# A change to a kernel

A Trainium2 kernel in raw Bass. Each change is traced through the code before it is run; then its result is given, and at the end why.

## The inputs

From the reference program:

~~~python
D_MODEL = 1024
BATCH = 1
SEQ = 512
DEPTH = 1
DEC_BATCH = 8
DEC_SEQ = 1
PAST_LEN = 4096
PAGE_SIZE = 128
D_A = D_MODEL
D_B = D_MODEL
N_MEM = 256
N_XHEADS = 4
D_XHEAD = D_MODEL // N_XHEADS
D_X = N_XHEADS * D_XHEAD
N_BRANCH = 3
K_A = 3
K_B = 31
D_FF = -(-8 * D_MODEL // (3 * 256)) * 256
SPLIT_SIZES = (D_A, D_A, D_A, D_B, D_B, D_X, N_BRANCH * D_MODEL)
D_IN = sum(SPLIT_SIZES)
EPS = 1e-6
kernel_name = "gated_branch_conv_xattn_decoder_step"
_drawn_inputs = setup_inputs
def setup_inputs(seed: int = 0) -> dict:
    key = jax.random.key(seed)
    ks = jax.random.split(key, 32)
    f32 = jnp.float32
    def nrm(k, shape, scale):
        return jax.random.normal(k, shape, f32) * scale
    def gain(k, shape):
        return 1.0 + 0.05 * jax.random.normal(k, shape, f32)
    L = DEPTH
    return {
        "x_prompt": nrm(ks[0], (BATCH, SEQ, D_MODEL), 1.0),
        "x_sample": nrm(ks[1], (DEC_BATCH, DEC_SEQ, D_MODEL), 1.0),
        "mem_prompt": nrm(ks[2], (BATCH, N_MEM, D_MODEL), 1.0),
        "cache_mem_k": nrm(ks[3], (L, DEC_BATCH, N_MEM, N_XHEADS, D_XHEAD), 1.0),
        "cache_mem_v": nrm(ks[4], (L, DEC_BATCH, N_MEM, N_XHEADS, D_XHEAD), 1.0),
        "state_conv_a": nrm(ks[5], (L, DEC_BATCH, K_A - 1, D_A), 1.0),
        "state_conv_b": nrm(ks[6], (L, DEC_BATCH, K_B - 1, D_B), 1.0),
        "norm_mix": gain(ks[7], (L, D_MODEL)),
        "w_in": nrm(ks[8], (L, D_MODEL, D_IN), D_MODEL ** -0.5),
        "b_gate": nrm(ks[9], (L, N_BRANCH * D_MODEL), 0.1),
        "conv_a_w": nrm(ks[10], (L, K_A, D_A), K_A ** -0.5),
        "w_out_a": nrm(ks[11], (L, D_A, D_MODEL), D_A ** -0.5),
        "conv_b_w": nrm(ks[12], (L, K_B, D_B), K_B ** -0.5),
        "conv_b_bias": nrm(ks[13], (L, D_B), 0.1),
        "ln_b_g": gain(ks[14], (L, D_B)),
        "ln_b_b": nrm(ks[15], (L, D_B), 0.1),
        "w_out_b": nrm(ks[16], (L, D_B, D_MODEL), D_B ** -0.5),
        "norm_mem": gain(ks[17], (L, D_MODEL)),
        "w_k": nrm(ks[18], (L, D_MODEL, N_XHEADS, D_XHEAD), D_MODEL ** -0.5),
        "w_v": nrm(ks[19], (L, D_MODEL, N_XHEADS, D_XHEAD), D_MODEL ** -0.5),
        "w_out_x": nrm(ks[20], (L, D_X, D_MODEL), D_X ** -0.5),
        "w_o": nrm(ks[21], (L, D_MODEL, D_MODEL), D_MODEL ** -0.5),
        "norm_ffn": gain(ks[22], (L, D_MODEL)),
        "w_ff_gate": nrm(ks[23], (L, D_MODEL, D_FF), D_MODEL ** -0.5),
        "w_ff_up": nrm(ks[24], (L, D_MODEL, D_FF), D_MODEL ** -0.5),
        "w_ff_down": nrm(ks[25], (L, D_FF, D_MODEL), D_FF ** -0.5),
        "norm_final": gain(ks[26], (D_MODEL,)),
    }
def setup_inputs(seed=0):
    import zlib
    import numpy as np
    out = dict(_drawn_inputs(seed))
    spreads = {}
    factors = {'ln_b_g': 3.178}
    for name, (base, spread) in spreads.items():
        noise = np.random.default_rng([zlib.crc32(name.encode()), seed]).standard_normal(out[name].shape)
        drawn = base * np.exp(spread * noise) if base else spread * noise
        out[name] = __import__('jax').numpy.asarray(drawn.astype(out[name].dtype))
    for name, factor in factors.items():
        out[name] = (out[name] * factor).astype(out[name].dtype)
    return out
~~~

## The kernel

This version passes the check below. Parts that the changes do not touch are left out, as marked.

~~~python
from contextlib import ExitStack
import numpy as np
import concourse.bass as bass
from concourse import mybir
P = 128
D = 1024
KT = D // P
TP, TS = 512, 8
TOK = TP + TS
HALF = TOK // 2
N_MEM, NH, DH = 256, 4, 256
K_A, K_B = 3, 31
D_FF = 2816
FT = D_FF // P
CW = 256
HK = KT // 2
EPS = 1e-6
BATCHES = ((0, 2), (2, 4), (4, 7))
# ... lines 19 to 24 stand in the diff
    0, 1, 2, 5, 8, 39, 40, 41, 42, 43)
C_KV, C_B, C_Q, C_CX, C_X, C_BA, C_A, C_GB, C_OB, C_WO, C_F, C_D, C_END = (
    0, 8, 16, 20, 28, 36, 40, 48, 52, 56, 60, 82, 94)
def number_uses():
    T, n = {}, 0
    def use(name, count=1):
        nonlocal n
        T[name] = n
        n += count
# ... lines 34 to 41 left out
    for h in range(NH):
# ... lines 43 to 45 left out
        use(f"q{h}1")
        if h == 0:
# ... lines 48 to 65 stand in the diff
    use("a", 16)
    use("gb", 10)
# ... lines 68 to 76 left out
def decoder_step(nc, x_prompt, x_sample, mem_prompt, cache_mem_k, cache_mem_v, state_conv_a,
# ... lines 78 to 82 left out
    ALU, ACT, AX = mybir.AluOpType, mybir.ActivationFunctionType, mybir.AxisListType
    T = number_uses()
    def chunks(w):
        return w.rearrange("(k p) n -> p k n", p=P)
    win = chunks(w_in[0])
    wk = chunks(w_k[0].rearrange("d h e -> d (h e)"))
# ... lines 89 to 101 stand in the diff
    def align(off):
        return -(-off // 32) * 32
    def at(name, shape, dt, off):
        size = 4 * int(np.prod(shape[1:]))
        used[name] = off + size
        return nc.alloc_sbuf_tensor_at(name, shape, dt, offset=base + off)
# ... lines 108 to 110 left out
    ACTV = KT * TOK
# ... lines 112 to 114 left out
    o_mg = align(o_ub + 4 * (KT + 1) * SLOT)
    o_h = o_mg + 4 * ACTV
# ... lines 117 to 124 left out
    xn = [part(b, 0) for b in (big_h, big_l)]
    br = [part(b, 1) for b in (big_h, big_l)]
# ... lines 127 to 132 left out
    o_p2h, o_p2l = o_bh + 8 * ACTV, o_bl + 8 * ACTV
# ... lines 134 to 140 left out
    ubyb = at("ubyb", [P, KT + 1, SLOT], f32, o_ub)
    merged = at("merged", [P, KT, TOK], f32, o_mg)
    yA = at("yA", [P, KT, TOK], f32, o_h)
    sgB = at("sgB", [P, KT, TOK], f32, o_h)
    h_sb = at("h_sb", [P, KT, TOK], f32, o_h)
    stage = [at(f"stage{n}", [P, D], f32, o_ub + 4 * D * n if n < 8 else o_h + 4 * D * (n - 6))
             for n in range(10)]
    prow = at("prow", [R_ALL, D], f32, o_h)
# ... lines 149 to 157 stand in the diff
    ys_st = at("ys_st", [TS, D], f32, o_ub + 16 * D)
    gfin = at("gfin", [P, D], f32, o_ub + 20 * D)
    junk = at("junk", [P, D], f32, o_ub + 24 * D)
    o = o_sm
    sg = at("sg", [P, 2, SG], f32, o)
    p_f = at("p_f", [P, 4, N_MEM], f32, o)
# ... lines 164 to 170 stand in the diff
    prm = at("prm", [P, KT, R_ALL], f32, o)
    o += 4 * KT * R_ALL
    ysb = at("ysb", [P, KT, TS], f32, o)
    o += 4 * KT * TS
    ysa = at("ysa", [P, KT, TS], f32, o)
# ... lines 176 to 188 stand in the diff
    o += 32
    st = at("st", [P, 64], f32, o)
    o += 256
    ss, rs_, mx, nb, rsum, rrec = (st[:, a:b] for a, b in ((0, 8), (8, 16), (16, 20), (20, 24), (24, 28), (28, 32)))
    mx32, nb32, rsum32, rrec32 = (st[0:NH * TS, 32 + n:33 + n] for n in range(4))
    ssy, rfin, t_ = st[:, 36:51], st[:, 51:56], st[:, 56:64]
    assert base + o <= nc.sbuf_usable_end, (base + o, nc.sbuf_usable_end)
    junk_norm = at("junk_norm", [P, D], f32, o_bh + 4 * (ACTV + KT * N_MEM))
    def flat(t):
        return t[:, :, :].rearrange("p a b -> p (a b)")
    prm_f, ubyb_f, merged_f, yA_f = flat(prm), flat(ubyb), flat(merged), flat(yA)
    def param(tile, row):
        if isinstance(tile, int):
            return prm[:, tile, row:row + 1]
        return prm_f[:, bass.ds(tile * R_ALL + row, 1)]
    ctx = ExitStack()
    with ctx:
        acc = [ctx.enter_context(nc.psum_tensor(f"acc{n}", [P, 2, 512], f32)) for n in range(4)]
        def sem(name):
            return ctx.enter_context(nc.semaphore(name))
        acc_done = sem("acc_done")
        acc_read = sem("acc_read")
# ... lines 211 to 218 left out
        ident_made = sem("ident_made")
# ... lines 220 to 236 left out
        at_hi = sem("at_hi")
        at_exp = sem("at_exp")
# ... lines 239 to 246 stand in the diff
        cv_step = sem("cv_step")
        cs_step = sem("cs_step")
        c_copied = sem("c_copied")
        u_used = sem("u_used")
        ca_step = sem("ca_step")
        v_hi = sem("v_hi")
# ... lines 253 to 256 left out
        a_sig = sem("a_sig")
        a_step = sem("a_step")
        gb_sig = sem("gb_sig")
        ln_step = sem("ln_step")
# ... lines 261 to 289 left out
        def halves(use):
            return acc[use % 4][:, :, 0:HALF]
# ... lines 292 to 297 left out
        def two(ap):
            return ap.rearrange("p (h t) -> p h t", h=2)
        def f(ap):
            return ap.bitcast(f32)
        @block.sync
        def _(sp):
# ... lines 304 to 359 left out
            sp.wait_ge(stored, 16 * 2)
            for s in range(2):
                sp.wait_ge(kv_stored[s], 16 * 4)
            sp.wait_ge(ubo_stored, 32)
            sp.wait_ge(uao_stored, 32)
            sp.wait_ge(y_out, 16 * 5)
        @block.gpsimd
        def _(pool):
            nc.gpsimd.memset(ident[:, :], 0.0).then_inc(ident_made, 1)
            nc.gpsimd.memset(ones[:, 0:4], 1.0 / D).then_inc(const_made, 1)
            nc.gpsimd.memset(ones[:, 4:8], EPS).then_inc(const_made, 1)
            nc.gpsimd.memset(st[:, :], 1.0).then_inc(stats_clear, 1)
# ... lines 372 to 379 stand in the diff
                    pool.wait_ge(w_hi, 2 * c + s + 1)
                    nc.gpsimd.tensor_tensor(w_l[:, c % 2, ks, :], w_raw[:, c % 2, ks, :], f(w_h[:, c % 2, ks, :]),
                                            ALU.subtract).then_inc(kv_w_lo, 1)
            for c in range(C_B, C_END):
                pool.wait_ge(w_neg, c - C_B + 1)
                pool.dma_start(w_l[:, c % 2, :, :].rearrange("p k n -> p (k n)"),
                               w_raw[:, c % 2, :, :].rearrange("p k n -> p (k n)"),
                               accum_op=ALU.add).then_inc(w_rest[c % 2], 16)
        @block.scalar
        def _(act):
            def done(use):
                act.wait_ge(acc_done, use + 1)
            def hi_part(slot, negative=True):
                for s in range(2):
                    ks = slice(s * HK, (s + 1) * HK)
                    nc.scalar.activation(w_h[:, slot, ks, :], w_raw[:, slot, ks, :], ACT.Copy).then_inc(w_hi, 1)
# ... lines 396 to 398 left out
            def split(c, slot, last_use=None):
                act.wait_ge(w_loaded[slot], (c // 2 + 1) * 16)
                if last_use is not None:
                    done(last_use)
                hi_part(slot, c >= C_B)
# ... lines 404 to 468 left out
            def probs_t(h):
                use = T[f"pt{h}"]
                done(use)
                nc.scalar.activation(pt_hl[0][:, :, :], acc[use % 4][:, :, :], ACT.Copy).then_inc(at_hi, 1)
            def out_t(h):
                use = T[f"o{h}"]
                done(use)
                nc.scalar.activation(br[0][:, 2 * h:2 * h + 2, 0:TP], acc[use % 4][:, :, :], ACT.Copy) \
                    .then_inc(at_hi, 1)
            for s in range(2):
                act.wait_ge(kv_stored[s], 16 * 4)
            def q_part(h, j):
# ... lines 481 to 484 left out
                nc.scalar.activation(two(q_hl[0][:, j, :]), halves(use), ACT.Copy).then_inc(q_hi, 1)
            for h in range(NH):
                split(C_Q + h + 1, (h + 1) % 2, T["b"] + 15 if h == 0 else T[f"q{h - 1}1"])
# ... lines 488 to 491 left out
                if h == 0:
                    act.wait_ge(acc_read, T["btail"] + 1)
                    act.dma_start(conv_b_prompt[0, 0], ubo[0:PAD, :]).then_inc(ubo_stored, 16)
# ... lines 495 to 505 stand in the diff
                if h == 0:
                    act.wait_ge(ubo_stored, 32)
                act.wait_ge(at_max, h + 1)
                for t in range(4):
                    nc.scalar.activation(p_f[:, t, :], acc[use % 4][:, t // 2, (t % 2) * N_MEM:(t % 2 + 1) * N_MEM],
# ... lines 511 to 555 stand in the diff
                        u0 = i * 8 + (t0 + 4 * p)
                        split_in_loop(i, 4, c0, 2 * p + 1, u0 - 1)
                        for j in range(2):
                            done(u0 + j)
                            act.wait_ge(acc_read, u0)
                            nc.scalar.activation(two(sg[:, j, 2:SG]), halves(t0 + 4 * p + j), ACT.Sigmoid,
                                                 bias=param(i * 4 + (2 * p + j), row)).then_inc(sig, 1)
                        split_in_loop(i, 4, c0, 2 * p + 2, u0 + 1)
            act.wait_ge(u_used, 1 + KT)
            gate_stage(T["x"], C_X, R_BG + BR_X, x_sig)
            for n in range(KT):
# ... lines 567 to 569 left out
                nc.scalar.activation(br[0][:, n, :], yA[:, n, :], ACT.Copy).then_inc(ba_hi, 1)
# ... lines 571 to 574 left out
            def gate_b(n, use):
# ... lines 576 to 580 left out
                nc.scalar.activation(two(sgB[:, n, :]), halves(use), ACT.Sigmoid,
                                     bias=prm[:, n, R_BG + BR_B:R_BG + BR_B + 1]).then_inc(gb_sig, 1)
# ... lines 583 to 697 left out
        def _(dve):
            V = nc.vector
            def done(use):
                dve.wait_ge(acc_done, use + 1)
# ... lines 702 to 734 left out
            V.tensor_copy(prm[:, :, :], blocks(T["param"], R_ALL)).then_inc(acc_read, 1)
# ... lines 736 to 800 left out
            def conv(tile, steps):
                y = ubyb_f[:, bass.ds(tile * SLOT, TP)]
                for k in steps:
                    if not isinstance(tile, int) or tile or k:
                        dve.wait_ge(cv_step, tile * K_B + min(k, K_B))
                    if k == K_B:
                        V.scalar_tensor_tensor(
                            ubyb_f[:, bass.ds(tile * SLOT + TP, TS)], ubyb_f[:, bass.ds(tile * SLOT + (SLOT + PAD + TP), TS)],
                            param(tile, R_CB + K_B - 1), flat(ysb)[:, bass.ds(tile * TS, TS)], ALU.mult, ALU.add) \
                            .then_inc(cs_step, 1)
                        continue
                    u = ubyb_f[:, bass.ds(tile * SLOT + (SLOT + k), TP)]
                    w = param(tile, R_CB + k)
                    if k == 0:
                        ins = V.tensor_scalar(y, u, w, param(tile, R_CBIAS), ALU.mult, ALU.add)
                    else:
                        ins = V.scalar_tensor_tensor(y, u, w, y, ALU.mult, ALU.add)
                    ins.then_inc(cv_step, 1)
# ... lines 819 to 821 left out
            for i in range(2):
                for p in range(2):
# ... lines 824 to 834 left out
                    for j in range(2):
                        n = 4 * i + 2 * p + j
                        done(u0 + 2 + j)
                        V.tensor_tensor(two(ubyb[:, n + 1, PAD:SLOT]), halves(u0 + 2 + j), two(sg[:, j, 2:SG]),
                                        ALU.mult).then_inc(acc_read, 1 if j else 3)
# ... lines 840 to 842 left out
            def lo_part(use, dst, src, release=1):
                nonlocal hi_count
                hi_count += 1
                done(use)
                dve.wait_ge(at_hi, hi_count)
                ins = V.tensor_tensor(dst[1], src, f(dst[0]), ALU.subtract)
                if release:
                    ins.then_inc(acc_read, release)
            def q_lo(h, j):
# ... lines 852 to 858 stand in the diff
                use = T[f"pt{h}"]
                lo_part(use, [q[:, :, :] for q in pt_hl], acc[use % 4][:, :, :], release)
# ... lines 861 to 878 stand in the diff
                scores = acc[use % 4][:, :, :].rearrange("p b (t m) -> p (b t) m", m=N_MEM)
                V.reduce_max(mx[:, :], scores, AX.X).then_inc(at_step, 1)
                dve.wait_ge(at_step, 2 * h + 1)
                V.tensor_scalar(nb[:, :], mx[:, :], -(DH ** -0.5), None, ALU.mult).then_inc(at_max, 1)
            def normalise(h, release):
                dve.wait_ge(at_exp, 4 * h + 4)
                V.reciprocal(rrec[:, :], rsum[:, :]).then_inc(at_step, 1)
                dve.wait_ge(at_step, 2 * h + 2)
                V.tensor_tensor(p_f[:, :, :], p_f[:, :, :],
                                rrec[:, :].rearrange("p (t m) -> p t m", m=1).broadcast_to([P, 4, N_MEM]),
                                ALU.mult).then_inc(acc_read, release)
            taps = (0, 14, 20, 25, 25)
            for h in range(NH):
# ... lines 892 to 894 left out
                if h:
                    probs_lo(h - 1)
                conv(2, range(taps[h], taps[h + 1]) if h else range(3, 8))
                q_lo(h, 1)
                if h == 0:
# ... lines 900 to 902 left out
                    conv(0, [K_B])
# ... lines 904 to 976 stand in the diff
                        dst = merged_f[:, bass.ds(i * (4 * TOK) + (2 * p + j) * TOK, TOK)]
# ... lines 978 to 984 stand in the diff
            dve.wait_ge(u_used, 1 + KT)
            for n in range(KT):
                done(T["ba"] + n)
                V.tensor_tensor(two(yA[:, n, :]), halves(T["ba"] + n), two(yA[:, n, :]), ALU.mult) \
# ... lines 989 to 1017 stand in the diff
                V.memset(mx[:, n // 2:n // 2 + 1], 0.0).then_inc(acc_read, 2)
            done(gb)
            for k in range(KT):
                ins = V.tensor_tensor(two(ubyb[:, k, 0:TOK]), two(ubyb[:, k, 0:TOK]), halves(gb), ALU.subtract)
                ins.then_inc(ln_sub, 1)
            dve.wait_ge(ln_sq, 1)
            V.tensor_copy(total, sg[:, 0, 0:TOK]).then_inc(acc_read, 1)
            dve.wait_ge(acc_read, gb + 1)
            for k in range(1, KT):
                dve.wait_ge(ln_sq, k + 1)
                V.tensor_tensor(total, total, sg[:, k % 2, 0:TOK], ALU.add).then_inc(ln_acc, 1)
# ... lines 1029 to 1033 left out
            V.reciprocal(sg[:, 1, 0:TOK], sg[:, 1, 0:TOK]).then_inc(acc_read, 1)
            dve.wait_ge(acc_read, gb + 6)
            def affine(k):
                V.scalar_tensor_tensor(ubyb[:, k, 0:TOK], ubyb[:, k, 0:TOK], param(k, R_LNG), sg[:, 1, 0:TOK],
                                       ALU.mult, ALU.mult).then_inc(z_aff, 1)
# ... lines 1039 to 1139 left out
        def _(pe):
            M = nc.tensor
            def free(use):
                if not isinstance(use, int) or use >= 4:
                    pe.wait_ge(acc_read, use - 3)
            def flip(out, src):
                rows = src.shape[0]
                return M.transpose(out, src, ident[0:rows, 0:rows])
# ... lines 1148 to 1172 left out
            def tile_lo(slot, j, use, x, k_at=0, ks=KT, stop=True, loaded=None):
# ... lines 1174 to 1177 left out
                for k in range(ks):
                    for b in range(2):
                        last = M.matmul(out[:, b, 0:HALF], w_l[:, slot, k, cols],
# ... lines 1181 to 1183 left out
            def tile(slot, j, use, x, c=None, beside=None):
                tile_hi(slot, j, use, x, first_half=c if c is None else (lambda s: 2 * c + s + 1), beside=beside)
                return tile_lo(slot, j, use, x, loaded=c)
            def chunk(c, slot, use, static, x, ready=None):
                def halves_of(s):
                    if isinstance(c, int):
                        return c * 2 + (s + 1)
                    return c[0] * (2 * c[1]) + (2 * c[2] + s + 1)
                for j in range(2):
                    free(use + j)
                    tile_hi(slot, j, static + j, x, ready=None if j else ready,
# ... lines 1195 to 1201 stand in the diff
                pe.wait_ge(row_scaled, n + 1)
                flip8(T["mem"] + n, stage[n], P)
            for c in range(8):
                use = T[f"kv{c}"]
                free(use)
# ... lines 1207 to 1223 left out
                last.then_inc(acc_done, 1)
                if 1 <= c <= NH:
# ... lines 1226 to 1232 left out
                    last.then_inc(acc_done, 1)
# ... lines 1234 to 1248 left out
            def q_tile(h, j):
                use = T[f"q{h}{j}"]
                free(use)
                tile(h % 2, j, use, xn, c=None if j else C_Q + h).then_inc(acc_done, 1)
            def probs_t(h):
                use = T[f"pt{h}"]
                free(use)
                pe.wait_ge(acc_read, T[f"s{h}"] + 1)
                for t in range(4):
# ... lines 1258 to 1272 stand in the diff
                free(use)
                if h == 0:
                    pe.wait_ge(kv_lo, 4)
                pe.wait_ge(acc_read, T[f"pt{h}"] + 1)
                for e in range(2):
                    for m in range(2):
                        cols = slice(h * DH + e * P, h * DH + (e + 1) * P)
                        for n, (v, p) in enumerate(((0, 0), (0, 1), (1, 0))):
                            last = M.matmul(acc[use % 4][:, e, :], vM[v][:, m, cols], pt_hl[p][:, m, :],
                                            start=m == 0 and n == 0, stop=m == 1 and n == 2)
                last.then_inc(acc_done, 1)
            for h in range(NH):
# ... lines 1285 to 1288 left out
                if h == 0:
                    use = T["btail"]
                    free(use)
                    pe.wait_ge(acc_read, T["b"] + 16)
# ... lines 1293 to 1306 stand in the diff
                    for e in range(2):
                        for n, (q, k) in enumerate(((0, 0), (0, 1), (1, 0))):
                            last = M.matmul(acc[use % 4][:, t // 2, (t % 2) * N_MEM:(t % 2 + 1) * N_MEM],
                                            q_hl[q][:, e, t * P:(t + 1) * P], kT[k][:, 2 * h + e, :],
                                            start=e == 0 and n == 0, stop=e == 1 and n == 2)
# ... lines 1312 to 1364 stand in the diff
            use = T["ctail"]
            free(use)
            pe.wait_ge(u_used, 1 + KT)
            flip8_back(use, lambda k: ua_tail[:, k, :], slice(0, TS + 2), TS + 2)
            pairs(T["a"], C_A, (xn, br), (ba_lo, KT))
            def mean(use, src):
                free(use)
                for b in range(2):
                    last = M.matmul(acc[use % 4][:, b, 0:HALF], ones[:, 0:1].broadcast_to([P, P]),
                                    src[:, b * HALF:(b + 1) * HALF], start=True, stop=True)
                last.then_inc(acc_done, 1)
# ... lines 1376 to 1382 stand in the diff
            mean(gb + 5, ubyb[:, KT, :])
            chunk(C_GB + 2, 0, gb + 6, gb + 6, xn)
            chunk(C_GB + 3, 1, gb + 8, gb + 8, xn)
            for j in range(4):
                chunk(C_OB + j, j % 2, T["ob"] + 2 * j, T["ob"] + 2 * j, zb, None if j else (z_lo, 0))
# ... lines 1388 to 1471 left out
~~~

## The check

Each version is built for the chip and then run in the instruction-level simulator with its race detector on. The run must end, and the outputs must be finite and agree with the reference within bounds. A version can fail by a data race, a semaphore race, a deadlock, NaN or inf, wrong values, a read of memory that it has not written, or a refusal by the build. The simulator fills memory that was never written with NaN and refuses most reads of bytes that still belong to an earlier tile.

## Change 1, to the kernel above

~~~diff
--- before.py
+++ after.py
@@ -19,6 +19,7 @@
 PAD = K_B - 1
 SLOT = PAD + TOK
 SG = 2 + TOK
+MA = 16
 COL_AB, COL_AC, COL_AX, COL_BV, COL_BG, COL_Q, COL_GATE = (n * D for n in range(7))
 BR_A, BR_B, BR_X = range(3)
 (R_MEM, R_MIX, R_BG, R_CA, R_CB, R_CBIAS, R_LNG, R_LNB, R_FFN, R_ALL) = (
@@ -48,18 +49,17 @@
             use("btail")
         if h:
             use(f"o{h - 1}")
-            use(f"qb{h - 1}0")
-            use(f"qb{h - 1}1")
-        use(f"qt{h}")
+        use(f"qr{h}")
         use(f"s{h}")
     use("c0")
-    use("qb30")
     use("pt3")
     use("c1")
-    use("qb31")
     use("o3")
-    use("cx", 24)
-    T["ss"], T["sp"] = T["cx"], T["cx"] + 1
+    for q in range(1, 8):
+        use(f"cx{q}", 2)
+        if q in (3, 5, 7):
+            use(f"so{(q - 3) // 2}")
+    use("so3")
     use("x", 16)
     use("ba", 8)
     use("ctail")
@@ -89,13 +89,15 @@
     wv = chunks(w_v[0].rearrange("d h e -> d (h e)"))
     woa, wob, wox, wo = (chunks(w[0]) for w in (w_out_a, w_out_b, w_out_x, w_o))
     wfg, wfu, wfd = (chunks(w[0]) for w in (w_ff_gate, w_ff_up, w_ff_down))
-    kcache, vcache = (c[0].rearrange("s m h e -> (s m) (h e)").rearrange("(a p) c -> p a c", p=P)
+    kcache, vcache = (c[0].rearrange("s m h e -> (s m) (h e)").rearrange("(p a) c -> p a c", a=MA)
                       for c in (cache_mem_k, cache_mem_v))
     kout, vout = (o[0, 0].rearrange("m h e -> m (h e)").rearrange("(t p) c -> p t c", p=P)
                   for o in (mem_k_out, mem_v_out))
     xs_dram = x_sample.rearrange("s t d -> (s t) d")
     sa_dram = state_conv_a[0].rearrange("s j d -> (s j) d")
     sb_dram = state_conv_b[0].rearrange("s j d -> (s j) d")
+    sc_dram = nc.dram_tensor("sc_scratch", [NH, P, MA], f32).ap()
+    p_dram = nc.dram_tensor("p_scratch", [NH, P, MA], f32).ap()
     SB_ROWS = TS * PAD // 2
     base = -(-nc.sbuf_base // 32) * 32
     used = {}
@@ -149,9 +151,10 @@
     kv_f = at("kv_f", [P, 2, 2, CW], f32, o_h + 4 * D)
     q_hl = [at(f"q_{n}", [P, 2, TOK], f32r, o_h + 8 * TOK * i) for i, n in enumerate("hl")]
     pt_hl = [at(f"pt_{n}", [P, 2, TP], f32r, o_h + 16 * TOK + 8 * TP * i) for i, n in enumerate("hl")]
-    p32 = at("p32", [NH * TS, N_MEM], f32, o_h)
-    k_st = at("k_st", [P, 2 * TS, DH], f32, o_mg)
-    v_st = at("v_st", [P, 2, TS, DH], f32, o_mg)
+    k_st = at("k_st", [P, MA, DH], f32, o_mg)
+    v_st = [at("v_st0", [P, MA, DH], f32, o_mg), at("v_st1", [P, MA, DH], f32, o_p2h)]
+    o_acc = at("o_acc", [P, 2, 2, DH], f32, o_p2l)
+    ln_sum = at("ln_sum", [P, TOK], f32, o_p2l)
     uao = at("uao", [TS + 2, D], f32, o_p2h)
     hg = [at(f"hg_{n}", [P, KT, TOK], f32r, o_ub + 4 * ACTV * i) for i, n in enumerate("hl")]
     y_st = at("y_st", [P, 4, D], f32, o_ub)
@@ -164,7 +167,8 @@
     nrm_t = at("nrm_t", [P, KT, P], f32, o)
     ubo = at("ubo", [PAD + TS, D], f32, o)
     o = align(o + 8 * SG)
-    qs_hl = [at(f"qs_{n}", [TS, DH], f32r, o + 4 * DH * i) for i, n in enumerate("hl")]
+    qrep = at("qrep", [P, 2, DH], f32, o)
+    p32 = at("p32", [NH * TS, N_MEM], f32, o)
     o += 8 * DH
     ident = at("ident", [P, P], f32, o)
     o += 4 * P
@@ -176,13 +180,11 @@
     o += 4 * KT * TS
     ua_tail = at("ua_tail", [P, KT, TS + 2], f32, o)
     o += 4 * KT * (TS + 2)
-    qs_f = at("qs_f", [P, 2, TS], f32, o)
-    o += 64
-    sc = at("sc", [P, 2, NH * TS], f32, o)
+    sc = at("sc", [P, NH, MA], f32, o)
     o += 256
-    pT = at("pT", [P, 2, NH * TS], f32, o)
+    pT = at("pT", [P, NH, MA], f32, o)
     o += 256
-    ident_r = at("ident_r", [TS, TS], f32r, o)
+    sel = at("sel", [P, TS], f32, o)
     o += 32
     ones = at("ones", [P, 8], f32, o)
     eps = ones[:, 4:5]
@@ -239,8 +241,14 @@
         at_max = sem("at_max")
         at_step = sem("at_step")
         k_loaded = [sem("k_loaded0"), sem("k_loaded1")]
-        v_loaded = [sem("v_loaded0"), sem("v_loaded1")]
+        v_loaded = [[sem(f"v_loaded{h}{n}") for n in range(2)] for h in range(2)]
         k_used = sem("k_used")
+        sel_made = sem("sel_made")
+        sc_out = sem("sc_out")
+        sc_rows = sem("sc_rows")
+        p_out = sem("p_out")
+        p_cols = sem("p_cols")
+        v_step = sem("v_step")
         ss_max = sem("ss_max")
         ss_exp = sem("ss_exp")
         ss_step = sem("ss_step")
@@ -372,8 +380,13 @@
             pool.wait_ge(ident_made, 1)
             nc.gpsimd.affine_select(out=ident[:, :], in_=ident[:, :], compare_op=ALU.not_equal, fill=1.0,
                                     base=0, pattern=[[-1, P]], channel_multiplier=1).then_inc(ident_made, 1)
-            pool.wait_ge(ident_made, 2)
-            nc.gpsimd.tensor_copy(ident_r[:, :], ident[0:TS, 0:TS]).then_inc(ident_made, 1)
+            nc.gpsimd.memset(sel[:, :], 1.0).then_inc(sel_made, 1)
+            pool.wait_ge(sel_made, 1)
+            nc.gpsimd.affine_select(out=sel[:, :], in_=sel[:, :], compare_op=ALU.is_ge, fill=0.0, base=0,
+                                    pattern=[[-MA, TS]], channel_multiplier=1).then_inc(sel_made, 1)
+            pool.wait_ge(sel_made, 2)
+            nc.gpsimd.affine_select(out=sel[:, :], in_=sel[:, :], compare_op=ALU.is_ge, fill=0.0, base=MA - 1,
+                                    pattern=[[MA, TS]], channel_multiplier=-1).then_inc(sel_made, 1)
             for c in range(C_B):
                 for s in range(2):
                     ks = slice(s * HK, (s + 1) * HK)
@@ -495,11 +508,8 @@
                     act.dma_start(conv_b_sample[0, :, PAD - 1, :], ubo[PAD:PAD + TS, :]).then_inc(ubo_stored, 16)
                 if h:
                     out_t(h - 1)
-                use = T[f"qt{h}"]
-                done(use)
-                nc.scalar.activation(qs_hl[0][:, :], acc[use % 4][0:TS, 0, 0:DH], ACT.Copy).then_inc(at_hi, 1)
                 if h:
-                    act.wait_ge(acc_read, T[f"qb{h - 1}0"] + 1)
+                    act.wait_ge(k_used, 2 * h - 1)
                     load_k(h, 0)
                 use = T[f"s{h}"]
                 done(use)
@@ -511,45 +521,53 @@
                                          ACT.Exp, bias=nb[:, t:t + 1], scale=DH ** -0.5,
                                          accum_out=rsum[:, t:t + 1]).then_inc(at_exp, 1)
                 if h:
-                    act.wait_ge(acc_read, T[f"qb{h - 1}1"] + 1)
+                    act.wait_ge(k_used, 2 * h)
                     load_k(h, 1)
-            def load_v(q):
-                h, n = divmod(q, 2)
-                act.dma_start(v_st[:, n, :, :], vcache[:, n * TS:(n + 1) * TS, h * DH:(h + 1) * DH]) \
-                    .then_inc(v_loaded[n], 16)
+            def load_v(h):
+                for n in range(2):
+                    act.dma_start(v_st[h % 2][:, n * TS:(n + 1) * TS, :],
+                                  vcache[:, n * TS:(n + 1) * TS, h * DH:(h + 1) * DH]).then_inc(v_loaded[h % 2][n], 16)
             def c_copy(n, use):
                 done(use)
                 nc.scalar.activation(two(sg[:, n, 2:SG]), halves(use), ACT.Copy).then_inc(c_copied, 1)
+            def sample_out(h):
+                use = T[f"so{h}"]
+                done(use)
+                nc.scalar.activation(br[0][:, 2 * h:2 * h + 2, TP:TOK],
+                                     acc[use % 4][:, 0, 0:2 * TS].rearrange("p (e s) -> p e s", e=2),
+                                     ACT.Copy).then_inc(v_hi, 1)
             split(C_CX + 1, 1, T["q31"])
             probs_t(3)
             c_copy(0, T["c0"])
-            act.wait_ge(k_used, 1)
-            load_v(0)
             c_copy(1, T["c1"])
             out_t(3)
-            use = T["ss"]
-            done(use)
+            load_v(1)
+            act.wait_ge(k_used, 8)
+            act.dma_start(sc_dram.rearrange("h p a -> p h a"), sc[:, :, :]).then_inc(sc_out, 16)
+            load_v(0)
+            split(C_CX + 2, 0, T["c1"])
+            act.wait_ge(sc_out, 16)
+            act.dma_start(p32[:, :], sc_dram.rearrange("h (s q) a -> (h s) (q a)", q=MA)).then_inc(sc_rows, 16)
             act.wait_ge(ss_max, 1)
-            nc.scalar.activation(p32[:, :], acc[use % 4][0:NH * TS, 0, 0:N_MEM], ACT.Exp, bias=nb32,
-                                 scale=DH ** -0.5, accum_out=rsum32).then_inc(ss_exp, 1)
-            act.wait_ge(acc_read, T["qb31"] + 1)
-            load_v(1)
-            for q in range(8):
-                u0 = T["cx"] + 3 * q
-                if q:
-                    split(C_CX + q + 1, (q + 1) % 2, u0 - 2 if q > 1 else T["c1"])
-                if q and q % 2 == 0:
+            nc.scalar.activation(p32[:, :], p32[:, :], ACT.Exp, bias=nb32, scale=DH ** -0.5,
+                                 accum_out=rsum32).then_inc(ss_exp, 1)
+            act.wait_ge(ss_step, 3)
+            act.dma_start(p_dram.rearrange("h (s q) a -> (h s) (q a)", q=MA), p32[:, :]).then_inc(p_out, 16)
+            for q in range(2, 8):
+                split(C_CX + q + 1, (q + 1) % 2, T[f"cx{q - 1}"] + 1)
+                if q == 2:
+                    act.wait_ge(p_out, 16)
+                    act.dma_start(pT[:, :, :], p_dram.rearrange("h p a -> p h a")).then_inc(p_cols, 16)
+                if q % 2 == 0:
+                    if q >= 4:
+                        act.wait_ge(v_step, MA * (q // 2 - 1))
+                        load_v(q // 2)
+                        sample_out(q // 2 - 2)
                     act.wait_ge(u_used, q + 1)
                     for n in range(2):
-                        c_copy(n, u0 + n)
-                use = u0 + 2
-                done(use)
-                h, n = divmod(q, 2)
-                nc.scalar.activation(br[0][:, 2 * h:2 * h + 2, TP + 4 * n:TP + 4 * n + 4],
-                                     acc[use % 4][:, 0, 0:8].rearrange("p (e s) -> p e s", e=2),
-                                     ACT.Copy).then_inc(v_hi, 1)
-                if q + 2 < 8:
-                    load_v(q + 2)
+                        c_copy(n, T[f"cx{q}"] + n)
+            for h in (2, 3):
+                sample_out(h)
             def gate_stage(t0, c0, row, sig):
                 with act.Fori(0, 2) as i:
                     for p in range(2):
@@ -852,7 +870,9 @@
                 use = T[f"q{h}{j}"]
                 done(use)
                 dve.wait_ge(q_hi, 2 * h + j + 1)
-                V.tensor_copy(qs_f[:, j, :], acc[use % 4][:, 1, HALF - TS:HALF])
+                V.tensor_copy(qrep[:, h % 2, j * P:(j + 1) * P].rearrange("p (s a) -> p s a", a=MA),
+                              acc[use % 4][:, 1, HALF - TS:HALF].rearrange("p (s a) -> p s a", a=1)
+                              .broadcast_to([P, TS, MA]))
                 V.tensor_tensor(two(q_hl[1][:, j, :]), halves(use), two(f(q_hl[0][:, j, :])),
                                 ALU.subtract).then_inc(acc_read, 1)
             def probs_lo(h, release=1):
@@ -861,18 +881,17 @@
             def out_lo(h, release=1):
                 use = T[f"o{h}"]
                 lo_part(use, [b[:, 2 * h:2 * h + 2, 0:TP] for b in br], acc[use % 4][:, :, :], release)
+            def query_rows(h):
+                use = T[f"qr{h}"]
+                done(use)
+                V.tensor_copy(qrep[:, h % 2, :], acc[use % 4][:, 0, 0:DH]).then_inc(acc_read, 1)
             def sample_scores(h, u):
                 dve.wait_ge(k_loaded[u], 16 * (h + 1))
-                use = T[f"qb{h}{u}"]
-                done(use)
-                for s in range(4):
-                    for m in range(2):
-                        a = (4 * u + s) * 2 + m
-                        col = (4 * u + s) * NH + h
-                        ins = V.scalar_tensor_tensor(
-                            k_st[:, a, :], k_st[:, a, :], 1.0, acc[use % 4][:, s // 2, (s % 2) * DH:(s % 2 + 1) * DH],
-                            ALU.mult, ALU.mult, accum_out=sc[:, m, col:col + 1])
-                return ins
+                dve.wait_ge(acc_read, T[f"qr{h}"] + 1)
+                for a in range(u * TS, (u + 1) * TS):
+                    ins = V.scalar_tensor_tensor(k_st[:, a, :], k_st[:, a, :], 1.0, qrep[:, h % 2, :],
+                                                 ALU.mult, ALU.mult, accum_out=sc[:, h, a:a + 1])
+                ins.then_inc(k_used, 1)
             def score_max(h):
                 use = T[f"s{h}"]
                 done(use)
@@ -904,73 +923,91 @@
                     conv(1, [K_B])
                 if h:
                     out_lo(h - 1)
-                    sample_scores(h - 1, 0).then_inc(acc_read, 1)
-                use = T[f"qt{h}"]
-                lo_part(use, [q[:, :] for q in qs_hl], acc[use % 4][0:TS, 0, 0:DH], 0)
+                    sample_scores(h - 1, 0)
+                query_rows(h)
                 score_max(h)
                 if h:
-                    sample_scores(h - 1, 1).then_inc(acc_read, 1)
+                    sample_scores(h - 1, 1)
                 else:
                     conv(2, range(8, 11))
-                normalise(h, 2)
+                normalise(h, 1)
                 if h == 0:
                     conv(2, range(11, taps[1]))
-            sample_scores(3, 0).then_inc(k_used, 1)
+            sample_scores(3, 0)
             dve.wait_ge(c_copied, 1)
-            probs_lo(3, 3)
+            probs_lo(3, 2)
+            sample_scores(3, 1)
             dve.wait_ge(c_copied, 2)
-            sample_scores(3, 1).then_inc(acc_read, 2)
-            use = T["ss"]
-            done(use)
-            V.reduce_max(mx32, acc[use % 4][0:NH * TS, 0, 0:N_MEM], AX.X).then_inc(ss_step, 1)
+            out_lo(3, 2)
+            V.memset(sg[:, :, 0:2], 0.0).then_inc(u_used, 1)
+            conv(2, range(taps[NH], CV))
+            dve.wait_ge(sc_rows, 16)
+            V.reduce_max(mx32, p32[:, :], AX.X).then_inc(ss_step, 1)
             dve.wait_ge(ss_step, 1)
             V.tensor_scalar(nb32, mx32, -(DH ** -0.5), None, ALU.mult).then_inc(ss_max, 1)
-            out_lo(3)
+            conv(3, range(0, 3))
             dve.wait_ge(ss_exp, 1)
             V.reciprocal(rrec32, rsum32).then_inc(ss_step, 1)
             dve.wait_ge(ss_step, 2)
             V.tensor_scalar(p32[:, :], p32[:, :], rrec32, None, ALU.mult).then_inc(ss_step, 1)
-            use = T["sp"]
-            done(use)
-            V.tensor_copy(pT[:, :, :], acc[use % 4][:, 0, 0:2 * NH * TS].rearrange("p (m c) -> p m c", m=2)) \
-                .then_inc(ss_step, 1)
-            V.memset(sg[:, :, 0:2], 0.0).then_inc(u_used, 1)
-            conv(2, range(taps[NH], CV))
-            with dve.Fori(0, 2) as i:
-                for p in range(2):
-                    u0 = i * 12 + (T["cx"] + 6 * p)
-                    def piece(n, use, static, release):
-                        done(use)
-                        dve.wait_ge(v_hi, i * 4 + (2 * p + n + 1))
-                        cols = slice(TP + 4 * n, TP + 4 * n + 4)
-                        h2 = bass.ds(i * 4 + 2 * p, 2)
-                        V.tensor_tensor(br[1][:, h2, cols], acc[static % 4][:, 0, 0:8].rearrange("p (e s) -> p e s", e=2),
-                                        f(br[0][:, h2, cols]), ALU.subtract).then_inc(acc_read, release)
-                    dve.wait_ge(c_copied, i * 4 + (2 * p + 2))
-                    piece(0, u0 + 2, T["cx"] + 6 * p + 2, 3)
-                    conv(i + 3, Q4[2 * p][:6])
-                    for j in range(2):
-                        n = i * 4 + (2 * p + j)
-                        done(u0 + (3 + j))
-                        V.tensor_tensor(two(sg[:, j, 2:SG]), halves(T["cx"] + 6 * p + 3 + j), two(sg[:, j, 2:SG]),
-                                        ALU.mult).then_inc(acc_read, 1)
-                        dve.wait_ge(acc_read, u0 + (4 + j))
-                        if j:
-                            piece(1, u0 + 5, T["cx"] + 6 * p + 5, 1)
-                        y = yA_f[:, bass.ds(n * TOK, TP)]
-                        V.tensor_scalar(y, sg[:, j, 0:TP], param(n, R_CA), None, ALU.mult).then_inc(ca_step, 1)
-                        V.scalar_tensor_tensor(yA_f[:, bass.ds(n * TOK + TP, TS)], sg[:, j, SG - TS:SG],
-                                               param(n, R_CA + 2), flat(ysa)[:, bass.ds(n * TS, TS)], ALU.mult, ALU.add)
-                        V.tensor_copy(flat(ua_tail)[:, bass.ds(n * (TS + 2), TS + 2)], sg[:, j, SG - TS - 2:SG])
-                        for k in (1, 2):
-                            dve.wait_ge(ca_step, i * 8 + (4 * p + 2 * j + k))
-                            V.scalar_tensor_tensor(y, sg[:, j, k:k + TP], param(n, R_CA + k), y, ALU.mult, ALU.add) \
-                                .then_inc(ca_step if k == 1 else u_used, 1)
-                        conv(i + 3, Q4[2 * p][6:] if j == 0 else Q4[2 * p + 1])
+            def sample_sum(h):
+                dve.wait_ge(p_cols, 16)
+                if h >= 2:
+                    done(T[f"so{h - 2}"])
+                for a in range(MA):
+                    if a % TS == 0:
+                        dve.wait_ge(v_loaded[h % 2][a // TS], 16 * (h // 2 + 1))
+                    o_ = o_acc[:, h % 2, a % 2, :]
+                    v, p = v_st[h % 2][:, a, :], pT[:, h, a:a + 1]
+                    if a < 2:
+                        ins = V.tensor_scalar(o_, v, p, None, ALU.mult)
+                    else:
+                        dve.wait_ge(v_step, MA * h + a - 1)
+                        ins = V.scalar_tensor_tensor(o_, v, p, o_, ALU.mult, ALU.add)
+                    ins.then_inc(v_step, 1)
+            def sample_lo(h):
+                use = T[f"so{h}"]
+                done(use)
+                dve.wait_ge(v_hi, h + 1)
+                cols = slice(TP, TOK)
+                V.tensor_tensor(br[1][:, 2 * h:2 * h + 2, cols],
+                                acc[use % 4][:, 0, 0:2 * TS].rearrange("p (e s) -> p e s", e=2),
+                                f(br[0][:, 2 * h:2 * h + 2, cols]), ALU.subtract).then_inc(acc_read, 1)
+            C4 = (range(3, 14), range(14, 22), range(22, 24), range(24, CV))
+            for it in range(4):
+                if it >= 2:
+                    sample_lo(it - 2)
+                if it:
+                    dve.wait_ge(c_copied, 2 * it + 2)
+                    V.memset(mx[:, 1:2], 0.0).then_inc(acc_read, 2)
+                    sample_sum((0, 1, 3)[it - 1])
+                taps_3 = C4[it]
+                conv(3, taps_3[:len(taps_3) // 2])
+                for j in range(2):
+                    n, use = 2 * it + j, T[f"cx{2 * it + 1}"] + j
+                    done(use)
+                    V.tensor_tensor(two(sg[:, j, 2:SG]), halves(use), two(sg[:, j, 2:SG]),
+                                    ALU.mult).then_inc(acc_read, 1)
+                    dve.wait_ge(acc_read, use + 1)
+                    y = yA[:, n, 0:TP]
+                    V.tensor_scalar(y, sg[:, j, 0:TP], param(n, R_CA), None, ALU.mult).then_inc(ca_step, 1)
+                    V.scalar_tensor_tensor(yA[:, n, TP:TOK], sg[:, j, SG - TS:SG], param(n, R_CA + 2),
+                                           ysa[:, n, :], ALU.mult, ALU.add)
+                    V.tensor_copy(ua_tail[:, n, :], sg[:, j, SG - TS - 2:SG])
+                    for k in (1, 2):
+                        dve.wait_ge(ca_step, 2 * n + k)
+                        V.scalar_tensor_tensor(y, sg[:, j, k:k + TP], param(n, R_CA + k), y, ALU.mult, ALU.add) \
+                            .then_inc(ca_step if k == 1 else u_used, 1)
+                    if j == 0:
+                        conv(3, taps_3[len(taps_3) // 2:])
+                if it == 2:
+                    sample_sum(2)
+            for h in (2, 3):
+                sample_lo(h)
             with dve.Fori(0, 2) as i:
                 for p in range(2):
                     u0 = i * 8 + (T["x"] + 4 * p)
-                    conv(i + 5, Q4[2 * p])
+                    conv(i + 4, Q4[2 * p])
                     dve.wait_ge(x_sig, i * 4 + (2 * p + 2))
                     for j in range(2):
                         done(u0 + (2 + j))
@@ -978,7 +1015,7 @@
                         V.tensor_tensor(two(dst), halves(T["x"] + 4 * p + 2 + j), two(sg[:, j, 2:SG]),
                                         ALU.mult).then_inc(acc_read, 1 if j else 3)
                         if j == 0:
-                            conv(i + 5, Q4[2 * p + 1])
+                            conv(i + 4, Q4[2 * p + 1])
             def ba_lo_part(n):
                 dve.wait_ge(ba_hi, n + 1)
                 V.tensor_tensor(br[1][:, n, :], yA[:, n, :], f(br[0][:, n, :]), ALU.subtract).then_inc(ba_lo, 1)
@@ -989,29 +1026,35 @@
                     .then_inc(acc_read, 1)
                 if n:
                     ba_lo_part(n - 1)
-                conv(7, range(4 * n, 4 * n + 4))
+                conv(6, range(4 * n, 4 * n + 4))
             ba_lo_part(KT - 1)
             done(T["ctail"])
             V.tensor_copy(uao[:, :].rearrange("p (b c) -> p b c", b=2), acc[T["ctail"] % 4][0:TS + 2, :, :]) \
                 .then_inc(acc_read, 1)
-            dve.wait_ge(cs_step, KT)
-            dve.wait_ge(cv_step, KT * K_B)
+            dve.wait_ge(cs_step, KT - 1)
+            dve.wait_ge(cv_step, (KT - 1) * K_B)
+            for k in range(1, KT - 1):
+                V.tensor_tensor(ln_sum[:, :], ubyb[:, k, 0:TOK], ubyb[:, 0, 0:TOK] if k == 1 else ln_sum[:, :],
+                                ALU.add).then_inc(ln_step, 1)
+                dve.wait_ge(ln_step, k)
+            for it in range(4):
+                u0 = T["a"] + 4 * it
+                if it < 3:
+                    conv(KT - 1, (range(0, 11), range(11, 22), range(22, CV))[it])
+                else:
+                    dve.wait_ge(cs_step, KT)
+                    dve.wait_ge(cv_step, KT * K_B)
+                    V.tensor_tensor(ln_sum[:, :], ubyb[:, KT - 1, 0:TOK], ln_sum[:, :], ALU.add).then_inc(ln_step, 1)
+                dve.wait_ge(a_sig, 2 * it + 2)
+                for j in range(2):
+                    n, use = 2 * it + j, u0 + 2 + j
+                    done(use)
+                    V.tensor_tensor(two(sg[:, j, 2:SG]), halves(use), two(sg[:, j, 2:SG]), ALU.mult) \
+                        .then_inc(a_step, 1)
+                    dve.wait_ge(a_step, n + 1)
+                    V.tensor_tensor(merged[:, n, :], merged[:, n, :], sg[:, j, 2:SG], ALU.add) \
+                        .then_inc(acc_read, 1 if j else 3)
             total = ubyb[:, KT, 0:TOK]
-            for k in range(1, KT):
-                V.tensor_tensor(total, ubyb[:, k, 0:TOK], ubyb[:, 0, 0:TOK] if k == 1 else total, ALU.add) \
-                    .then_inc(ln_step, 1)
-                dve.wait_ge(ln_step, k)
-            with dve.Fori(0, 2) as i:
-                for p in range(2):
-                    u0 = i * 8 + (T["a"] + 4 * p)
-                    dve.wait_ge(a_sig, i * 4 + (2 * p + 2))
-                    for j in range(2):
-                        done(u0 + (2 + j))
-                        V.tensor_tensor(two(sg[:, j, 2:SG]), halves(T["a"] + 4 * p + 2 + j), two(sg[:, j, 2:SG]),
-                                        ALU.mult).then_inc(a_step, 1)
-                        dve.wait_ge(a_step, i * 4 + (2 * p + j + 1))
-                        dst = merged_f[:, bass.ds(i * (4 * TOK) + (2 * p + j) * TOK, TOK)]
-                        V.tensor_tensor(dst, dst, sg[:, j, 2:SG], ALU.add).then_inc(acc_read, 1 if j else 3)
             gb = T["gb"]
             def gates_read(n):
                 dve.wait_ge(gb_sig, n + 2)
@@ -1195,7 +1238,7 @@
                             first_half=None if j else halves_of)
                 for j in range(2):
                     tile_lo(slot, j, static + j, x, loaded=None if j else c).then_inc(acc_done, 1)
-            pe.wait_ge(ident_made, 3)
+            pe.wait_ge(ident_made, 2)
             pe.wait_ge(prow_in, 16 * 9)
             flip8(T["param"], prow, R_ALL)
             for n in range(2):
@@ -1258,15 +1301,13 @@
                     for m in range(2):
                         last = flip(acc[use % 4][:, m, t * P:(t + 1) * P], p_f[:, t, m * P:(m + 1) * P])
                 last.then_inc(acc_done, 1)
-            def sample_rows(h, u):
-                pe.wait_ge(at_max, h + 1)
-                use = T[f"qb{h}{u}"]
+            def query_rows(h):
+                use = T[f"qr{h}"]
                 free(use)
-                for s in range(4):
-                    row = ident_r[:, 4 * u + s:4 * u + s + 1].broadcast_to([TS, P])
-                    for n in range(2):
-                        last = M.matmul(acc[use % 4][:, s // 2, (s % 2) * DH:(s % 2 + 1) * DH], row,
-                                        qs_hl[n][:, :], start=n == 0, stop=n == 1)
+                pe.wait_ge(acc_read, T[f"q{h}1"] + 1)
+                for j in range(2):
+                    last = M.matmul(acc[use % 4][:, 0, j * P:(j + 1) * P],
+                                    qrep[:, h % 2, j * P:(j + 1) * P], ident[:, :], start=True, stop=True)
                 last.then_inc(acc_done, 1)
             def out_t(h):
                 use = T[f"o{h}"]
@@ -1293,14 +1334,7 @@
                     flip8_back(use, lambda k: ubyb[:, k + 1, :], slice(SLOT - TS - PAD, SLOT), PAD + TS)
                 if h:
                     out_t(h - 1)
-                    sample_rows(h - 1, 0)
-                    sample_rows(h - 1, 1)
-                use = T[f"qt{h}"]
-                free(use)
-                pe.wait_ge(acc_read, T[f"q{h}1"] + 1)
-                for j in range(2):
-                    last = flip(acc[use % 4][0:TS, 0, j * P:(j + 1) * P], qs_f[:, j, :])
-                last.then_inc(acc_done, 1)
+                query_rows(h)
                 use = T[f"s{h}"]
                 free(use)
                 for t in range(4):
@@ -1312,53 +1346,25 @@
                 last.then_inc(acc_done, 1)
             free(T["c0"])
             tile(0, 0, T["c0"], xn, c=C_CX).then_inc(acc_done, 1)
-            sample_rows(3, 0)
             probs_t(3)
             free(T["c1"])
             tile(0, 1, T["c1"], xn).then_inc(acc_done, 1)
-            sample_rows(3, 1)
             out_t(3)
-            use = T["ss"]
-            free(use)
-            pe.wait_ge(acc_read, T["qb31"] + 1)
-            for m in range(2):
-                last = flip(acc[use % 4][0:NH * TS, 0, m * P:(m + 1) * P], sc[:, m, :])
-            last.then_inc(acc_done, 1)
-            use = T["sp"]
-            free(use)
-            pe.wait_ge(ss_step, 3)
-            for m in range(2):
-                last = flip(acc[use % 4][:, 0, m * NH * TS:(m + 1) * NH * TS], p32[:, m * P:(m + 1) * P])
-            last.then_inc(acc_done, 1)
-            pe.wait_ge(ss_step, 4)
-            for q in range(8):
-                u0, (h, half) = T["cx"] + 3 * q, divmod(q, 2)
-                def sample_out(k, u0=u0, h=h, half=half):
-                    e, s = k // 4, k % 4
-                    for m in range(2):
-                        col = (4 * half + s) * NH + h
-                        last = M.matmul(acc[(u0 + 2) % 4][:, 0, k:k + 1], v_st[:, half, 2 * s + m, e * P:(e + 1) * P],
-                                        pT[:, m, col:col + 1], start=m == 0, stop=m == 1)
-                    return last
-                if q == 0:
-                    free(u0 + 2)
-                    pe.wait_ge(v_loaded[0], 16)
-                    piece_0 = sample_out
-                    continue
-                free(u0)
-                if q == 1:
-                    def beside(k):
-                        for n in ((), (), (), (0, 1), (2, 3), (4, 5), (6, 7))[k]:
-                            last = piece_0(n)
-                            if n == KT - 1:
-                                last.then_inc(acc_done, 1)
-                    tile(half, 0, u0, xn, c=C_CX + q, beside=beside).then_inc(acc_done, 1)
-                else:
-                    tile(half, 0, u0, xn, c=C_CX + q).then_inc(acc_done, 1)
-                free(u0 + 2)
-                pe.wait_ge(v_loaded[half], 16 * (h + 1))
-                tile(half, 1, u0 + 1, xn, beside=sample_out).then_inc(acc_done, 1)
-                sample_out(KT - 1).then_inc(acc_done, 1)
+            def sample_out(h):
+                use = T[f"so{h}"]
+                free(use)
+                pe.wait_ge(v_step, MA * (h + 1))
+                for e in range(2):
+                    for n in range(2):
+                        last = M.matmul(acc[use % 4][:, 0, e * TS:(e + 1) * TS], o_acc[:, h % 2, n, e * P:(e + 1) * P],
+                                        sel[:, :], start=n == 0, stop=n == 1)
+                last.then_inc(acc_done, 1)
+            pe.wait_ge(sel_made, 3)
+            for q in range(1, 8):
+                chunk(C_CX + q, q % 2, T[f"cx{q}"], T[f"cx{q}"], xn)
+                if q >= 3 and q % 2:
+                    sample_out((q - 3) // 2)
+            sample_out(3)
             pairs(T["x"], C_X, (xn, br), (acc_read, T["x"]))
             for j in range(4):
                 chunk(C_BA + j, j % 2, T["ba"] + 2 * j, T["ba"] + 2 * j, xn)
@@ -1376,7 +1382,7 @@
             gb = T["gb"]
             pe.wait_ge(const_made, 2)
             pe.wait_ge(ln_step, KT - 1)
-            mean(gb, ubyb[:, KT, :])
+            mean(gb, ln_sum[:, :])
             chunk(C_GB, 0, gb + 1, gb + 1, xn)
             chunk(C_GB + 1, 1, gb + 3, gb + 3, xn)
             pe.wait_ge(ln_acc, KT - 1)
~~~

### Trace

1. Hunks in order.
- `MA = 16`.
- Numbering: the qb/qt/ss/sp uses go; `qr{h}`, `cx{q}` for q=1..7 and `so{h}` come.
- The caches are viewed as `(p a)`; two DRAM scratch tensors are added.
- `p32` moves onto `qrep`; `v_st` becomes two tiles (`o_mg`, `o_p2h`); `o_acc` and `ln_sum` sit at `o_p2l`.
- `sc` and `pT` are re-shaped and `sel` is added in the small area; semaphores are added.
- Pool builds `sel`.
- ACT: `load_k` waits on `k_used`, DMA round trips through DRAM, a new cx loop.
- DVE: `query_rows`, `sample_scores`, `sample_sum`, `sample_lo`; the conv tiles shift by one.
- PE: `query_rows`, chunks, `sample_out`, and mean over `ln_sum`.

2. Space. `qrep` is 2·256·4 = 2048 bytes, equal to `o += 8 * DH`. `sc` and `pT` are 4·16·4 = 256 each, and `sel` is 32. `qs_f`'s 64 bytes go, so the small area shrinks. `v_st` is 16·256·4 = 16384 bytes against the 4·ACTV = 16640 spacing of parts; `o_acc` is 4096.

3. Layout. Cache row p·16+a equals s·256+m, so p = 16s+q and m = 16q+a. `h (s q) a -> (h s) (q a)` gives row (h,s), column 16q+a = m: h stride 2048 = 8·256, so both groups merge. `pT[p,h,a]` reads p_dram the same way back. Scores and V agree on (p, a).

4. `qrep`. `q_lo` writes each query replicated 16 times along the free axis: partition e, column 16s+a. PE multiplies it as the stationary operand by `ident`, giving out[16s+a, e]. PE first waits `acc_read, T[f"q{h}1"] + 1`, incremented by the DVE instruction after the copy. DVE writes the rows back after `done(use)`, and `sample_scores` waits `T[f"qr{h}"] + 1`, set by that copy. Could q_lo(h) overwrite rows still needed? sample_scores(h-1) uses the other slot, and sample_scores(h-2,1) ran earlier on DVE, ahead of the reciprocal in normalise(h-1) that DVE waits for on `at_step`. No clash.

5. acc_read in the h loop. Order is o{h-1}, qr{h}, s{h}; out_lo gives 1, query_rows 1, normalise 1. The removed qs copy took one `at_hi`, and its lo_part took one `hi_count`; both are gone, so probs/out pairing holds. ACT waits 2h-1 and 2h on `k_used` before reloading each half: for h=1, values 1 and 2, from sample_scores(0,0) and (0,1). Their own waits need only earlier loads and the earlier qr, and nothing ahead of them on DVE waits for the reload that they release, so no cycle.

6. Tail numbering with c0=B: pt3 B+1, c1 B+2, o3 B+3, cx1 B+4, cx2 B+6, cx3 B+8, so0 B+10, cx4 B+11, cx5 B+13, so1 B+15, cx6 B+16, cx7 B+18, so2 B+20, so3 B+21, x B+22.
DVE releases: probs_lo(3,2) to B+2; out_lo(3,2) to B+4; it=0 to B+6; it=1 memset B+8, products B+10; it=2 sample_lo B+11, memset B+13, products B+15; it=3 B+16, B+18, B+20; the last two sample_lo B+22. This meets x exactly.

7. Deadlock question. PE cx3's second tile needs B+6, given by it=0, which needs only c copies and cx1. so0 needs B+7 and `v_step` 16: it=1's memset and sample_sum(0). The second cx5 tile needs B+11, i.e. sample_lo(0), needing `v_hi` 1 from ACT at q=4, after split on cx3+1 and v_step 16; none needs cx5. cx7's second tile needs B+16, i.e. sample_lo(1), from ACT q=6 after cx5 and v_step 32. sample_sum(2) needs load_v(2), issued at q=4; sample_sum(3) needs load_v(3), at q=6. `u_used` 3, 5, 7 arrive after it=0, 1, 2. PE reaches so3 after cx7 with v_step 64. No cycle found.

8. DRAM round trip. ACT: k_used 8, store sc, wait `sc_out` 16, load p32, wait ss_max. DVE waits `sc_rows` before the max. Exp in place starts after ss_max, which follows the completed max. The probabilities are stored after ss_step 3, pT is loaded after `p_out` 16, and `p_cols` 16 gates sample_sum. The Trainium skill's DMA page says a dependent DMA must wait for the earlier one's full semaphore; each does. Does p32 hit live `qrep` slot 0? Its last reader is sample_scores(2,1), covered by k_used 8.

9. `load_v(1)` has no wait of its own and writes `o_p2h`. The lines placing other tiles there are left out; kT and vM are the likely occupants. It follows out_t(3), whose `done(T["o3"])` follows every score and output matmul on PE, whose matmuls complete in program order. `load_v(0)` on `k_st`'s bytes waits k_used 8. load_v(2) waits 16 and load_v(3) waits 32, the ends of sums 0 and 1. `o_acc` is first written after DVE's done(o3) in out_lo(3).

10. sample_sum. Taps a=0,1 start two sums; a=2 waits MA·h+1, so a=0 has finished; a=15 waits 16h+14, so a=13 has. For h>=2, `done(T[f"so{h - 2}"])` frees the slot. Order of sums is 0,1,2,3 (it=1; it=2 start and end; it=3), matching v_step's thresholds.

11. `sel`: kept where p-16s>=0 and 15-p+16s>=0, each pass waited on. PE waits sel_made 3. sample_out contracts over p into 8 columns per e. A second start in one bank clears bits there, which the PSUM page warns about, but e=0 has both its matmuls finished before e=1 starts, so its data stays. `ident_made` tops at 2 and PE waits 2.

12. Convolutions. y_k goes in slot k, u_k in slot k+1, so order matters: tile 2 finishes, tile 3 takes 0..2 then C4, the loop does 4 and 5, ba does 6 with 4n..4n+3 through 31, and the a stage does 7. `cs_step, KT - 1` and `(KT - 1) * K_B` match seven finished tiles. Q4 and CV lines are left out; C4 and the 0/11/22 split end at CV.

13. `ln_sum`: six adds for k=1..6, then the seventh after tile 7; PE waits 7. It overlays `o_acc`, whose last reader so3 was awaited in sample_lo(3). `total` in slot 8 is now first written after conv 7 has read u_7, by the squares copy. The a loop keeps a_sig 2it+2, a_step n+1 and the 3/1 releases. `uao` follows sample_lo(3) on DVE, whose `done(use)` follows PE's wait for v_step 64, so v_st1 is spent.

14. yA at `o_h` is first written in it=0, after DVE's done(o3); q_hl and pt_hl are dead by then. br sample columns are complete before PE's x stage reads br, for which it waits acc_read B+22.

15. Weighing: counts, layouts and reuse all close in printed lines. The riskiest new access is load_v(1) over `o_p2h`, closed by out_t(3)'s `done(use)`. The remaining doubt is in left-out placements. The forecast is a pass.

Verdict before the run: it passes the check (chance of passing: 82 in 100).

### Result

The version passed the check. It also gave the right result on a Trainium2 chip.

## Why change 1 passed

A near version failed with a semaphore race:

~~~text
SemaphoreRace: DVE (I-2262) waits for semaphore $146 v_loaded0 >= 48, which can be met by Activation (I-870) (incremented it to 48) and also by Activation (I-871) (incremented it to 64): on hardware the wait may pass after either.
~~~

From that version to this one:

~~~diff
--- before.py
+++ after.py
@@ -242,5 +242,5 @@
         at_step = sem("at_step")
         k_loaded = [sem("k_loaded0"), sem("k_loaded1")]
-        v_loaded = [sem("v_loaded0"), sem("v_loaded1")]
+        v_loaded = [[sem(f"v_loaded{h}{n}") for n in range(2)] for h in range(2)]
         k_used = sem("k_used")
         sel_made = sem("sel_made")
@@ -527,5 +527,5 @@
                 for n in range(2):
                     act.dma_start(v_st[h % 2][:, n * TS:(n + 1) * TS, :],
-                                  vcache[:, n * TS:(n + 1) * TS, h * DH:(h + 1) * DH]).then_inc(v_loaded[h % 2], 16)
+                                  vcache[:, n * TS:(n + 1) * TS, h * DH:(h + 1) * DH]).then_inc(v_loaded[h % 2][n], 16)
             def c_copy(n, use):
                 done(use)
@@ -957,5 +957,5 @@
                 for a in range(MA):
                     if a % TS == 0:
-                        dve.wait_ge(v_loaded[h % 2], 32 * (h // 2) + (16 if a == 0 else 32))
+                        dve.wait_ge(v_loaded[h % 2][a // TS], 16 * (h // 2 + 1))
                     o_ = o_acc[:, h % 2, a % 2, :]
                     v, p = v_st[h % 2][:, a, :], pT[:, h, a:a + 1]
~~~

The riskiest place is the gating of V in `sample_sum`. `load_v(h)` issues two DMAs back to back, one for each half of `v_st[h % 2]`, and the sum starts on the first half while the second may still be in flight.

In the near version both halves increment `v_loaded[h % 2]`. For h=2, a=0 its wait is 32·1+16 = 48. The message says that this `v_loaded0 >= 48` can be met by I-870 (to 48) and by I-871 (to 64). Only `load_v(0)` and `load_v(2)` raise that semaphore, by 32 each, so the increments to 48 and 64 are the two half loads of `load_v(2)`. The Trainium skill's DMA page gives the rule: a DMA's engines finish independently, so with two DMAs in flight on one semaphore a wait can pass before the first has landed.

In this version `.then_inc(v_loaded[h % 2][n], 16)` gives each slot and half its own semaphore, and DVE waits `16 * (h // 2 + 1)`: 16 for h=0 and 1, 32 for h=2 and 3. Reuse is ordered too. `load_v(2)` follows `act.wait_ge(v_step, MA * (q // 2 - 1))`, which is 16 at q=4, after sum 0 waited for both of its halves; `load_v(3)` follows 32 likewise. One load at a time can therefore raise any of the four semaphores.

The trace in hindsight. The forecast was right. One word is too strong: step 7 says that B+6 "needs only c copies and cx1", but DVE also passes its `sc_rows` and `ss_exp` waits before it=0; neither needs cx3, so the conclusion holds. B to B+22, the `v_step` thresholds and the `sel` bounds recount correctly. Steps 6, 7 and 10 carried most of it.

The trace never examined the `v_loaded` waits, though: steps 9 and 10 treat slot reuse and `v_step` only, and step 15 names `load_v(1)` over `o_p2h` as riskiest. The access that broke the near version was left unchecked.

Step 9 guesses the occupants of `o_p2h` ("kT and vM are the likely occupants"), and step 12 relies on the unprinted `CV` and `Q4`. The simulator pass settles those placements and tap splits for the checker, and the chip gave the right result.

To carry over. When one load is split into several DMAs so that compute can begin on the first part, check that each part in flight has its own semaphore, and that its next increment is ordered after the earlier wait, or after the increments that this wait counted.
